# A change to a kernel

A Trainium2 kernel in raw Bass. Each change is traced through the code before it is run; then its result is given, and at the end why.

## The inputs

From the reference program:

~~~python
D_MODEL = 1024
BATCH = 1
SEQ = 1024
DEPTH = 1
HEAD_DIM = 64
BLOCK_Q = 128
NORM_EPS = 1e-6
NEG_INF = -1e30
ATTN_SCALE = HEAD_DIM ** -0.5
SWA_HEADS = 4
SWA_KV_HEADS = 2
SWA_GROUP = SWA_HEADS // SWA_KV_HEADS
SWA_WINDOW = 128
FOX_HEADS = 4
SB_HEADS = 4
DSA_HEADS = 4
IDX_HEADS = 4
IDX_DIM = 64
IDX_SCALE = IDX_DIM ** -0.5
DSA_TOPK_MAX = 256
T5_BUCKETS = 32
T5_MAX_DISTANCE = 128
T5_HEADS = SWA_HEADS + DSA_HEADS
N_BRANCHES = 4
BRANCH_WIDTH = 4 * HEAD_DIM
N_GROUPS = 4
EXPERTS_PER_GROUP = 8
N_EXPERTS = N_GROUPS * EXPERTS_PER_GROUP
EXPERT_FF = 512
TOP_K_IN_GROUP = 2
MOE_BLOCK = 128
IN_COLS = sum(IN_SPLITS)
kernel_name = 'hybrid_gated_swa_fox_stickbreak_dsa_hmoe'
_drawn_inputs = setup_inputs
def setup_inputs(seed: int = 0) -> dict:
    key = jax.random.key(seed)
    ks = jax.random.split(key, 17)
    f32 = jnp.float32
    nrm = lambda k, shp: jax.random.normal(k, shp, f32)
    return {
        'x': nrm(ks[0], (BATCH, SEQ, D_MODEL)),
        'norm_mix_g': 1.0 + 0.02 * nrm(ks[1], (DEPTH, D_MODEL)),
        'w_in': nrm(ks[2], (DEPTH, D_MODEL, IN_COLS)) * D_MODEL ** -0.5,
        'forget_bias': jax.random.uniform(ks[3], (DEPTH, FOX_HEADS), f32, 1.0, 5.0),
        'attn_sinks': 0.5 * nrm(ks[4], (DEPTH, SWA_HEADS)),
        'qk_gain': 1.0 + 0.02 * nrm(ks[5], (DEPTH, 3, 2, HEAD_DIM)),
        'w_branch': nrm(ks[6], (DEPTH, N_BRANCHES, BRANCH_WIDTH, D_MODEL)) * BRANCH_WIDTH ** -0.5,
        'w_out': nrm(ks[7], (DEPTH, D_MODEL, D_MODEL)) * D_MODEL ** -0.5,
        't5_table': 0.5 * nrm(ks[8], (T5_BUCKETS, T5_HEADS)),
        'norm_ffn_g': 1.0 + 0.02 * nrm(ks[9], (DEPTH, D_MODEL)),
        'w_router_group': nrm(ks[10], (DEPTH, D_MODEL, N_GROUPS)) * D_MODEL ** -0.5,
        'b_router_group': 0.01 * nrm(ks[11], (DEPTH, N_GROUPS)),
        'w_router_expert': nrm(ks[12], (DEPTH, D_MODEL, N_EXPERTS)) * D_MODEL ** -0.5,
        'b_router_expert': 0.01 * nrm(ks[13], (DEPTH, N_EXPERTS)),
        'w_expert_up': nrm(ks[14], (DEPTH, N_EXPERTS, D_MODEL, 2 * EXPERT_FF)) * D_MODEL ** -0.5,
        'w_expert_down': nrm(ks[15], (DEPTH, N_EXPERTS, EXPERT_FF, D_MODEL)) * EXPERT_FF ** -0.5,
    }
def setup_inputs(seed=0):
    import zlib
    import numpy as np
    out = dict(_drawn_inputs(seed))
    spreads = {}
    factors = {'attn_sinks': 200.0, 'qk_gain': 4.021, 'b_router_group': 10.437, 'b_router_expert': 3.004}
    for name, (base, spread) in spreads.items():
        noise = np.random.default_rng([zlib.crc32(name.encode()), seed]).standard_normal(out[name].shape)
        drawn = base * np.exp(spread * noise) if base else spread * noise
        out[name] = jnp.asarray(drawn.astype(out[name].dtype))
    for name, factor in factors.items():
        out[name] = (out[name] * factor).astype(out[name].dtype)
    return out
~~~

## The kernel

This version passes the check below. Parts that the changes do not touch are left out, as marked.

~~~python
from contextlib import ExitStack, contextmanager
import numpy as np
import concourse.bass as bass
from concourse import mybir
ALU = mybir.AluOpType
ACT = mybir.ActivationFunctionType
AX = mybir.AxisListType.X
F32 = mybir.dt.float32
FR = mybir.dt.float32r
BF16 = mybir.dt.bfloat16
I32 = mybir.dt.int32
U32 = mybir.dt.uint32
P = 128
D = 1024
T = 1024
KC = D // P
NT = T // P
HALF = 512
# ... lines 19 to 36 left out
GROUPS, PER_GROUP, EXPERTS, FF = 4, 8, 32, 512
MAX_BLOCKS = 48
SLOTS = (MAX_BLOCKS + 4) * P
PAIR, RING, RAW = 2, 4, 12
UP_PAIRS, DOWN_PAIRS = KC // PAIR, FF // P // PAIR
PAIRS = UP_PAIRS + DOWN_PAIRS
# ... lines 43 to 45 left out
    def sem(name):
        made.append(nc.alloc_semaphore(name))
        return made[-1]
# ... lines 49 to 51 left out
def multiply(pe, out, lhs, rhs, after_first=None):
    for k, ((a_hi, a_lo), (b_hi, b_lo)) in enumerate(zip(lhs, rhs)):
        pe.matmul(out, a_hi, b_hi, start=(k == 0), stop=False)
        pe.matmul(out, a_hi, b_lo, start=False, stop=False)
        last = pe.matmul(out, a_lo, b_hi, start=False, stop=(k == len(lhs) - 1))
        if k == 0 and after_first is not None:
            after_first()
    return last
# ... lines 60 to 63 left out
def build(nc, a, out):
# ... lines 65 to 73 left out
    otok = dram("otok", (T, D))
    h2d = dram("h2d", (T, D))
    slots = dram("slots", (SLOTS, 2), I32)
    with ExitStack() as top:
        ident = top.enter_context(nc.sbuf_tensor("ident", [P, P], F32))
        lg = top.enter_context(nc.sbuf_tensor("lg", [P, NT, 36], F32))
        with ExitStack() as mem:
            selm = mem.enter_context(nc.sbuf_tensor("selm", [P, sum(range(3, NT + 1)), P], F32))
            sel_at = {i: sum(range(3, i + 1)) for i in range(2, NT)}
            with ExitStack() as early:
                hT = [early.enter_context(nc.sbuf_tensor(f"hT{n}", [P, KC, T], FR)) for n in ("_hi", "_lo")]
# ... lines 85 to 89 left out
        with ExitStack() as mem:
            mergedT = mem.enter_context(nc.sbuf_tensor("mergedT", [P, KC, T], F32))
            w_out = mem.enter_context(nc.sbuf_tensor("w_out", [P, KC, D], F32))
# ... lines 93 to 96 left out
        ring = weight_ring(nc, top)
        route(nc, a, lg, eblk, pairs, slots, ring)
        experts(nc, a, ident, eblk, pairs, slots, h2d, out, ring)
def norm_input(nc, a, ident, hT):
    x = a["x"]
    with ExitStack() as c:
        sb = lambda n, s, d=F32: c.enter_context(nc.sbuf_tensor(n, s, d))
        sem = c.enter_context(semaphores(nc))
        xt = [sb(f"ni_x{s}", [P, D]) for s in range(2)]
        xn = [sb(f"ni_xn{s}", [P, D]) for s in range(2)]
        junk = [sb(f"ni_junk{s}", [P, D]) for s in range(2)]
# ... lines 108 to 112 left out
        pt = [c.enter_context(nc.psum_tensor(f"ni_pt{s}", [P, KC, P], F32)) for s in range(2)]
# ... lines 114 to 138 left out
        def _(act):
            act.preload_act_table_set("sqrt_and_others")
            with act.Fori(0, NT // 2) as it:
                for s in range(2):
# ... lines 143 to 145 left out
                    act.activation(sd[s][:, :], ss[s][:, :], ACT.Sqrt, scale=1.0 / D, bias=EPS).then_inc(rooted, 1)
        @block.vector
        def _(dve):
# ... lines 149 to 152 left out
            with dve.Fori(0, NT // 2) as it:
# ... lines 154 to 159 left out
                for s in range(2):
# ... lines 161 to 169 left out
                    dve.tensor_tensor(lo, hf[s][:, :, :], hi.bitcast(F32), ALU.subtract).then_inc(parted, 1)
        @block.tensor
        def _(pe):
            pe.sem_inc(turned, 2)
            pe.wait_ge(ident_done, 2)
            with pe.Fori(0, NT // 2) as it:
                for s in range(2):
                    pe.wait_ge(scaled, it * 2 + s + 1 + 2)
                    pe.wait_ge(stored, it * 2 + s + 1)
                    for k in range(KC):
                        last = pe.transpose(pt[s][:, k, :], xn[s][:, k * P:(k + 1) * P], ident[:, :])
                    last.then_inc(turned, 1)
def project(nc, a, hT, iw, qkh, qkl, vtok):
    outs = [t.rearrange("(c p) t -> c p t", p=P) for t in (qkh, qkl)]
    pieces = QK_CHUNKS + KC
    with ExitStack() as c:
        sb = lambda n, s, d=F32: c.enter_context(nc.sbuf_tensor(n, s, d))
        sem = c.enter_context(semaphores(nc))
        raw = [sb(f"pj_raw{s}", [P, KC * P]) for s in range(2)]
        wh = [sb(f"pj_wh{s}", [P, KC, P], FR) for s in range(2)]
        wl = [sb(f"pj_wl{s}", [P, KC, P], FR) for s in range(2)]
        vh = sb("pj_vh", [P, KC, V_PAD], FR)
        vl = sb("pj_vl", [P, KC, V_PAD], FR)
        gc = sb("pj_gain", [P, QK_CHUNKS])
        heads_mean = sb("pj_heads_mean", [P, P])
        sq = [sb(f"pj_sq{h}", [P, HALF]) for h in range(2)]
        sd = [sb(f"pj_sd{h}", [P, HALF]) for h in range(2)]
        rc = [sb(f"pj_rc{h}", [P, HALF]) for h in range(2)]
        ob = [sb(f"pj_out{s}", [P, T]) for s in range(2)]
        oh = [sb(f"pj_oh{s}", [P, T], FR) for s in range(2)]
        ol = [sb(f"pj_ol{s}", [P, T], FR) for s in range(2)]
        ps = [[c.enter_context(nc.psum_tensor(f"pj_ps{s}{h}", [P, HALF], F32)) for h in range(2)] for s in range(2)]
        nps = [c.enter_context(nc.psum_tensor(f"pj_nps{h}", [P, HALF], F32)) for h in range(2)]
        w_loaded = [sem(f"pj_w_loaded{s}") for s in range(2)]
        w_high = sem("pj_w_high")
        w_low = sem("pj_w_low")
# ... lines 206 to 221 left out
        def _(sp):
            def load(k, s):
                sp.wait_ge(w_low, k + 1)
                sp.dma_start(raw[s][:, :], a["w_qk"][bass.ds(k, 1)].rearrange("a p n -> p (a n)")).then_inc(w_loaded[s], 16)
            def load_v(k):
                sp.wait_ge(w_low, QK_CHUNKS + k + 1)
                sp.dma_start(raw[(k + 1) % 2][:, 0:V_PAD], a["w_v"][k]).then_inc(w_loaded[(k + 1) % 2], 16)
# ... lines 229 to 255 left out
        def _(pool):
            pool.sem_inc(w_low, 2)
# ... lines 258 to 261 left out
            def low(k, s):
                pool.wait_ge(w_high, k + 1)
                w3 = wh[s][:, :, :].rearrange("p k n -> p (k n)")
                pool.tensor_tensor(wl[s][:, :, :].rearrange("p k n -> p (k n)"), raw[s][:, :], w3.bitcast(F32),
                                   ALU.subtract).then_inc(w_low, 1)
            def low_v(k):
                pool.wait_ge(w_high, QK_CHUNKS + k + 1)
                pool.tensor_tensor(vl[:, k, :], raw[(k + 1) % 2][:, 0:V_PAD], vh[:, k, :].bitcast(F32),
                                   ALU.subtract).then_inc(w_low, 1)
# ... lines 271 to 280 left out
        def _(act):
            act.preload_act_table_set("sqrt_and_others")
            def high(k, s):
                act.wait_ge(w_loaded[s], loads(k, s))
                act.wait_ge(multiplied, k * 2 + 2)
                act.activation(wh[s][:, :, :], raw[s][:, :].rearrange("p (k n) -> p k n", k=KC), ACT.Copy).then_inc(w_high, 1)
            def high_v(k):
                act.wait_ge(w_loaded[(k + 1) % 2], 16 * ((QK_CHUNKS + k) // 2 + 1))
                act.activation(vh[:, k, :], raw[(k + 1) % 2][:, 0:V_PAD], ACT.Copy).then_inc(w_high, 1)
            def loads(k, s):
                return (k - s) * 8 + 16
            def next_high(it, s):
                act.wait_ge(w_loaded[s], it * 16 + 32)
                act.wait_ge(multiplied, (it * 2 + s) * 2 + 2 + 4)
                act.activation(wh[s][:, :, :], raw[s][:, :].rearrange("p (k n) -> p k n", k=KC), ACT.Copy).then_inc(w_high, 1)
# ... lines 296 to 316 left out
        def _(dve):
# ... lines 318 to 326 left out
            def out_parts(k, s):
# ... lines 328 to 331 left out
                dve.tensor_tensor(ol[s][:, :], ob[s][:, :], oh[s][:, :].bitcast(F32), ALU.subtract).then_inc(o_low, 1)
            with dve.Fori(0, NORMED // 2) as it:
                for s in range(2):
                    for h in range(2):
# ... lines 336 to 340 left out
                        dve.scalar_tensor_tensor(ob[s][:, h * HALF:(h + 1) * HALF], ps[s][h][:, :],
# ... lines 342 to 344 left out
            def plain(k, s):
                for h in range(2):
# ... lines 347 to 349 left out
                    dve.tensor_scalar(ob[s][:, h * HALF:(h + 1) * HALF], ps[s][h][:, :], gc[:, bass.ds(k, 1)], None,
# ... lines 351 to 356 left out
            for t in range(NT):
# ... lines 358 to 365 left out
                dve.tensor_copy(ob[s][:, 0:HALF], ps[s][0][:, :]).then_inc(evacuated, 1)
                dve.wait_ge(multiplied, k * 2 + 2 + 4)
                dve.tensor_copy(ob[s][:, HALF:V_COLS], ps[s][1][:, 0:V_COLS - HALF]).then_inc(evacuated, 1)
# ... lines 369 to 371 left out
        def _(pe):
# ... lines 373 to 381 left out
            def chunk(k, s, between=None):
                pe.wait_ge(w_low, k + 1 + 2)
                for h in range(2):
                    pe.wait_ge(evacuated, k * 2 + h + 1)
                    cols = slice(h * HALF, (h + 1) * HALF)
                    multiply(pe, ps[s][h][:, :], [(wh[s][:, q, :], wl[s][:, q, :]) for q in range(KC)],
                             [(hT[0][:, q, cols], hT[1][:, q, cols]) for q in range(KC)],
# ... lines 389 to 398 left out
            pe.wait_ge(w_low, pieces + 2)
            for t in range(NT):
                k = QK_CHUNKS + t
                rows = slice(t * P, (t + 1) * P)
                for h, (f, n) in enumerate(((0, HALF), (HALF, V_PAD - HALF))):
# ... lines 404 to 406 left out
def select_and_gate(nc, a, hT, iw, selm, sel_at, qkh, qkl, gatesT, crow, t5line, t5tile):
    with ExitStack() as c:
        sb = lambda n, s, d=F32: c.enter_context(nc.sbuf_tensor(n, s, d))
        sem = c.enter_context(semaphores(nc))
        iq = sb("sg_iq", [P, NH, T], FR)
        ik = sb("sg_ik", [P, 2, T], FR)
# ... lines 413 to 415 left out
        fhl = sb("sg_fhl", [NH, 2, T], FR)
        neg = sb("sg_neg", [NH, 2, T], FR)
        one = sb("sg_one", [NH, T], FR)
# ... lines 419 to 428 left out
        raw = [sb(f"sg_raw{s}", [P, KC * P]) for s in range(2)]
        wh = [sb(f"sg_wh{s}", [P, KC, P], FR) for s in range(2)]
        wl = [sb(f"sg_wl{s}", [P, KC, P], FR) for s in range(2)]
        go = [sb(f"sg_go{s}", [P, T]) for s in range(2)]
        si = [c.enter_context(nc.psum_tensor(f"sg_si{s}", [P, T], F32)) for s in range(2)]
        gp = [[c.enter_context(nc.psum_tensor(f"sg_gp{s}{h}", [P, HALF], F32)) for h in range(2)] for s in range(2)]
# ... lines 435 to 454 left out
        w_high = sem("sg_w_high")
        w_low = sem("sg_w_low")
# ... lines 457 to 462 left out
        def _(sp):
# ... lines 464 to 468 left out
            for part, qk in enumerate((qkh, qkl)):
                rows = slice(part * HD, (part + 1) * HD)
# ... lines 471 to 473 left out
            def load(k, s):
                sp.dma_start(raw[s][:, :], a["w_gate"][k].rearrange("a p n -> p (a n)")).then_inc(w_loaded[s], 16)
# ... lines 476 to 481 left out
            with sp.Fori(0, n // 2 - 1) as it:
                for s in range(2):
                    sp.wait_ge(w_low, it * 2 + s + 1)
# ... lines 485 to 490 left out
        def _(pool):
# ... lines 492 to 513 left out
            with pool.Fori(0, 2 * KC) as it:
                for s in range(2):
                    pool.wait_ge(w_high, it * 2 + s + 1)
                    w2 = wh[s][:, :, :].rearrange("p k n -> p (k n)")
                    pool.tensor_tensor(wl[s][:, :, :].rearrange("p k n -> p (k n)"), raw[s][:, :], w2.bitcast(F32),
                                       ALU.subtract).then_inc(w_low, 1)
# ... lines 520 to 522 left out
        def _(act):
# ... lines 524 to 536 left out
            def high(s, loads, used):
                act.wait_ge(w_loaded[s], loads)
                act.wait_ge(gated, used)
                act.activation(wh[s][:, :, :], raw[s][:, :].rearrange("p (k n) -> p k n", k=KC), ACT.Copy).then_inc(w_high, 1)
            def sigmoid(k, s, stores):
                for h in range(2):
# ... lines 543 to 545 left out
                    act.activation(go[s][:, h * HALF:(h + 1) * HALF], gp[s][h][:, :], ACT.Sigmoid).then_inc(sigmoided, 1)
# ... lines 547 to 556 left out
        def _(dve):
# ... lines 558 to 569 left out
            dve.tensor_tensor(fb[:, :], fb[:, :], fa[:, :], ALU.subtract).then_inc(f_dve, 1)
# ... lines 571 to 575 left out
            dve.tensor_tensor(fhl[:, 1, :], fg[:, :], f32(fhl[:, 0, :]), ALU.subtract).then_inc(f_dve, 1)
# ... lines 577 to 622 left out
        def _(pe):
# ... lines 624 to 630 left out
            for u, (i, h) in enumerate(units):
                if u >= 2:
                    pe.wait_ge(rectified, u - 1)
                for f in range(0, (i + 1) * P, HALF):
                    n = min(HALF, (i + 1) * P - f)
                    for part in range(2):
                        last = pe.matmul(si[u % 2][:, f:f + n], iq[:, h, i * P:(i + 1) * P], ik[:, part, f:f + n],
                                         start=(part == 0), stop=(part == 1))
                last.then_inc(scored, 1)
# ... lines 640 to 645 left out
            with pe.Fori(0, 2 * KC) as it:
                for s in range(2):
                    pe.wait_ge(w_low, it * 2 + s + 1)
                    for h in range(2):
                        pe.wait_ge(sigmoided, it * 4 + s * 2 + h + 1)
                        cols = slice(h * HALF, (h + 1) * HALF)
                        multiply(pe, gp[s][h][:, :], [(wh[s][:, q, :], wl[s][:, q, :]) for q in range(KC)],
                                 [(hT[0][:, q, cols], hT[1][:, q, cols]) for q in range(KC)]).then_inc(gated, 1)
class Chain:
    def __init__(self, sem, per_iteration):
        self.sem, self.per, self.n = sem, per_iteration, 0
# ... lines 657 to 661 left out
def attention(nc, a, ident, selm, sel_at, qkh, qkl, vtok, crow, t5tile, otok):
    with ExitStack() as c:
        sb = lambda n, s, d=F32: c.enter_context(nc.sbuf_tensor(n, s, d))
        sem = c.enter_context(semaphores(nc))
        m = dict(
# ... lines 667 to 680 left out
            s_ps=[c.enter_context(nc.psum_tensor(f"at_sps{s}", [P, T], F32)) for s in range(2)],
            t_ps=[c.enter_context(nc.psum_tensor(f"at_tps{s}", [P, 4, P], F32)) for s in range(2)],
            o_ps=[c.enter_context(nc.psum_tensor(f"at_ops{s}", [P, HALF], F32)) for s in range(2)],
        )
        sets = [dict(
            q=[sb(f"at_q{n}{s}", [P, T], FR) for s in range(2)],
            kh=[sb(f"at_kh{n}{s}", [P, T], FR) for s in range(2)],
            kl=[sb(f"at_kl{n}{s}", [P, T], FR) for s in range(2)],
            qc=[sb(f"at_qc{n}{s}", [P, T], FR) for s in range(2)] if n == 0 else None,
# ... lines 690 to 721 left out
        def load(sp, kind, h, s):
# ... lines 723 to 727 left out
            for half in range(2):
                rows = slice(half * HD, (half + 1) * HD)
# ... lines 730 to 754 left out
def mixer(nc, kind, next_kind, m, ident, selm, sel_at, load, qk_loaded, v_loaded, otok):
# ... lines 756 to 769 left out
    with ExitStack() as c:
        new = c.enter_context(semaphores(nc))
        sem = lambda n: new(f"{kind}_{n}")
# ... lines 773 to 786 left out
        def copy_turned(engine, it, u):
            for g in range(first_group[u], first_group[u + 1]):
# ... lines 789 to 793 left out
                if act_turns:
                    ins = engine.activation(dst, src, ACT.Copy)
# ... lines 796 to 864 left out
        def _(dve):
# ... lines 866 to 877 left out
            def shape(it, u):
# ... lines 879 to 891 left out
                if kind == "sb":
                    dve.wait_ge(soft, it * N + u + 1)
                    chain.did(dve.scalar_tensor_tensor(m["sp"][:, 0:W], S[:, 0:W], 0.0, t[u % 2][:, 0:W],
                                                       ALU.max, ALU.add))
# ... lines 896 to 901 left out
                    dve.tensor_tensor(X[:, 0:W], S[:, 0:W], X[:, 0:W], ALU.subtract).then_inc(shaped, 1)
# ... lines 903 to 950 left out
        def _(pe):
# ... lines 952 to 956 left out
            def score(it, u):
# ... lines 958 to 963 left out
                products = ((m["q"][s], m["kh"][s]), (m["qc" if kind == "fox" else "q"][s], m["kl"][s]))
                for f in range(0, W, HALF):
                    n = min(HALF, W - f)
# ... lines 967 to 971 left out
                    for j, (q, k) in enumerate(products):
                        last = pe.matmul(m["s_ps"][u % 2][:, f:f + n], q[:, i * P:(i + 1) * P], k[:, k0 + f:k0 + f + n],
                                         start=(j == 0 and not masked), stop=(j == 1), skip_group_check=masked)
                last.then_inc(logits, 1)
            def turn(it, u):
                pe.wait_ge(weighed, it * N + u + 1 + 2)
                for g in range(first_group[u], first_group[u + 1]):
                    _, b, n = groups[g]
                    pe.wait_ge(copied, it * NG + g + 1)
                    for j in range(n):
                        last = pe.transpose(m["t_ps"][g % 2][:, j, :], x[u % 2][:, (b + j) * P:(b + j + 1) * P],
                                            ident[:, :])
                    last.then_inc(turned, 1)
            def apply(it, u):
# ... lines 986 to 991 left out
                for j, kb in enumerate(ks):
                    last = pe.matmul(m["o_ps"][u % 2][:, 0:P], m["pT"][u % 2][:, j, :], m["v"][s][:, kb, :],
                                     start=(j == 0), stop=(j == len(ks) - 1))
                last.then_inc(summed, 1)
# ... lines 996 to 1004 left out
def merge(nc, a, ident, otok, gatesT, mergedT, w_out):
    with ExitStack() as c:
        sb = lambda n, s, d=F32: c.enter_context(nc.sbuf_tensor(n, s, d))
        sem = c.enter_context(semaphores(nc))
        ot = [sb(f"mg_ot{s}", [P, D]) for s in range(2)]
        oh = sb("mg_oh", [P, KC, T], FR)
        ol = sb("mg_ol", [P, KC, T], FR)
        raw = [sb(f"mg_raw{s}", [P, 4 * 2 * P]) for s in range(2)]
        wh = [sb(f"mg_wh{s}", [P, 4 * 2, P], FR) for s in range(2)]
        wl = [sb(f"mg_wl{s}", [P, 4 * 2, P], FR) for s in range(2)]
        gt = [sb(f"mg_g{s}", [P, 4, T]) for s in range(2)]
        tmp = [sb(f"mg_tmp{s}", [P, HALF]) for s in range(2)]
        pt = [c.enter_context(nc.psum_tensor(f"mg_pt{s}", [P, KC, P], F32)) for s in range(2)]
        ps = [c.enter_context(nc.psum_tensor(f"mg_ps{s}", [P, HALF], F32)) for s in range(4)]
# ... lines 1019 to 1024 left out
        w_high = sem("mg_w_high")
        w_low = sem("mg_w_low")
# ... lines 1027 to 1033 left out
        def _(sp):
            def load_w(k, s):
                sp.dma_start(raw[s][:, :], a["w_br"][k].rearrange("a p n -> p (a n)")).then_inc(w_loaded[s], 16)
# ... lines 1037 to 1047 left out
            with sp.Fori(0, KC // 2 - 1) as it:
                for s in range(2):
                    sp.wait_ge(w_low, it * 2 + s + 1)
# ... lines 1051 to 1055 left out
        def _(pool):
            with pool.Fori(0, KC // 2) as it:
                for s in range(2):
                    pool.wait_ge(w_high, it * 2 + s + 1)
                    w2 = wh[s][:, :, :].rearrange("p k n -> p (k n)")
                    pool.tensor_tensor(wl[s][:, :, :].rearrange("p k n -> p (k n)"), raw[s][:, :], w2.bitcast(F32),
                                       ALU.subtract).then_inc(w_low, 1)
        @block.scalar
        def _(act):
            act.sem_inc(o_high, 1)
            with act.Fori(0, NT // 2) as it:
                for s in range(2):
                    act.wait_ge(turned, it * 2 + s + 1 + 2)
                    act.wait_ge(o_high, it * 2 + s + 1)
                    act.activation(oh[:, :, bass.ds((it * 2 + s) * P, P)], pt[s][:, :, :], ACT.Copy).then_inc(o_high, 1)
            with act.Fori(0, KC // 2) as it:
                for s in range(2):
                    act.wait_ge(w_loaded[s], it * 16 + 16)
                    act.wait_ge(multiplied, it * 16 + s * 8 + 8)
                    act.activation(wh[s][:, :, :], raw[s][:, :].rearrange("p (k n) -> p k n", n=P), ACT.Copy).then_inc(w_high, 1)
        @block.vector
        def _(dve):
            dve.sem_inc(gated, 4)
            dve.sem_inc(o_low, 2)
            with dve.Fori(0, NT // 2) as it:
                for s in range(2):
                    cols = bass.ds((it * 2 + s) * P, P)
                    dve.wait_ge(o_high, it * 2 + s + 1 + 1)
                    dve.tensor_tensor(ol[:, :, cols], pt[s][:, :, :], oh[:, :, cols].bitcast(F32),
                                      ALU.subtract).then_inc(o_low, 1)
            with dve.Fori(0, KC // 2) as it:
                for s in range(2):
                    dve.wait_ge(g_loaded[s], it * 16 + 16)
                    for b in range(4):
                        for h in range(2):
                            n = b * 2 + h
                            na = (b - 1) * 2 + h
                            cols = slice(h * HALF, (h + 1) * HALF)
                            mt = mergedT[:, bass.ds(it * 2 + s, 1), cols].rearrange("p a t -> p (a t)")
                            dve.wait_ge(multiplied, it * 16 + s * 8 + n + 1 + 16)
                            if b == 0:
                                dve.tensor_tensor(mt, ps[n % 4][:, :], gt[s][:, b, cols], ALU.mult).then_inc(gated, 1)
# ... lines 1098 to 1100 left out
                            dve.tensor_tensor(tmp[h][:, :], ps[n % 4][:, :], gt[s][:, b, cols], ALU.mult).then_inc(gated, 1)
# ... lines 1102 to 1104 left out
        def _(pe):
            pe.sem_inc(turned, 2)
            pe.sem_inc(multiplied, 16)
            with pe.Fori(0, NT // 2) as it:
                for s in range(2):
                    pe.wait_ge(o_loaded[s], it * 16 + 16)
                    pe.wait_ge(o_low, it * 2 + s + 1)
                    for k in range(KC):
                        last = pe.transpose(pt[s][:, k, :], ot[s][:, k * P:(k + 1) * P], ident[:, :])
                    last.then_inc(turned, 1)
            pe.wait_ge(o_low, NT + 2)
            with pe.Fori(0, KC // 2) as it:
                for s in range(2):
                    pe.wait_ge(w_low, it * 2 + s + 1)
                    for b in range(4):
                        for h in range(2):
                            n = b * 2 + h
                            cols = slice(h * HALF, (h + 1) * HALF)
                            pe.wait_ge(gated, it * 16 + s * 8 + n + 1)
                            multiply(pe, ps[n % 4][:, :], [(wh[s][:, 2 * b + k, :], wl[s][:, 2 * b + k, :]) for k in range(2)],
                                     [(oh[:, 2 * b + k, cols], ol[:, 2 * b + k, cols]) for k in range(2)]).then_inc(multiplied, 1)
def output_and_router(nc, a, ident, lg, mergedT, w_out, out, h2d):
    x = a["x"]
    with ExitStack() as c:
        sb = lambda n, s, d=F32: c.enter_context(nc.sbuf_tensor(n, s, d))
        sem = c.enter_context(semaphores(nc))
        wh = sb("or_wh", [P, KC, D], FR)
        wl = sb("or_wl", [P, KC, D], FR)
        wr = sb("or_wr", [P, KC, P])
        br = sb("or_br", [P, 36])
        g = sb("or_g", [P, D])
        mh = [sb(f"or_mh{s}", [P, KC, P], FR) for s in range(2)]
        ml = [sb(f"or_ml{s}", [P, KC, P], FR) for s in range(2)]
        xt = [sb(f"or_x{s}", [P, D]) for s in range(2)]
        x2 = [sb(f"or_x2{s}", [P, D]) for s in range(2)]
        h2 = [sb(f"or_h2{s}", [P, D]) for s in range(2)]
        hT = [sb(f"or_hT{s}", [P, KC, P]) for s in range(2)]
        junk = sb("or_junk", [P, D])
# ... lines 1143 to 1145 left out
        yp = [c.enter_context(nc.psum_tensor(f"or_yp{s}", [P, D], F32)) for s in range(2)]
        tp = c.enter_context(nc.psum_tensor("or_tp", [P, KC, P], F32))
        lp = [c.enter_context(nc.psum_tensor(f"or_lp{s}", [P, HALF], F32)) for s in range(2)]
        small_loaded = sem("or_small_loaded")
        w_high = sem("or_w_high")
        w_low = sem("or_w_low")
# ... lines 1152 to 1170 left out
        def _(sp):
# ... lines 1172 to 1185 left out
            sp.dma_start(g[:, :], a["norm_ffn_g"].to_broadcast([P, D])).then_inc(small_loaded, 16)
# ... lines 1187 to 1194 left out
        def _(act):
            act.preload_act_table_set("sqrt_and_others")
            for k in range(KC):
                act.activation(wh[:, k, :], w_out[:, k, :], ACT.Copy).then_inc(w_high, 1)
            def root(it):
                for s in range(2):
# ... lines 1201 to 1203 left out
                    act.activation(sd[s][:, :], ss[s][:, :], ACT.Sqrt, scale=1.0 / D, bias=EPS).then_inc(rooted, 1)
            def copy(it):
                for s in range(2):
                    act.wait_ge(turned, it * 2 + s + 1 + 2)
                    act.wait_ge(routed, it * 2 + s + 1)
                    act.activation(hT[s][:, :, :], tp[:, :, :], ACT.Copy).then_inc(copied, 1)
# ... lines 1210 to 1215 left out
        def _(dve):
# ... lines 1217 to 1222 left out
            def parts(it, s):
# ... lines 1224 to 1226 left out
                dve.tensor_tensor(ml[s][:, :, :], tile, mh[s][:, :, :].bitcast(F32), ALU.subtract).then_inc(m_low, 1)
            def add(it, s):
# ... lines 1229 to 1231 left out
                dve.tensor_tensor(x2[s][:, :], yp[s][:, :], xt[s][:, :], ALU.add).then_inc(summed, 1)
# ... lines 1233 to 1248 left out
            for k in range(KC):
                dve.wait_ge(w_high, k + 1)
                dve.tensor_tensor(wl[:, k, :], w_out[:, k, :], wh[:, k, :].bitcast(F32), ALU.subtract).then_inc(w_low, 1)
            dve.wait_ge(small_loaded, 48)
            def step(it, last=False):
                for s in range(2):
                    dve.wait_ge(multiplied, it * 2 + s + 1)
                    if not last:
# ... lines 1257 to 1263 left out
            step(n_it - 1, last=True)
# ... lines 1265 to 1267 left out
        def _(pe):
# ... lines 1269 to 1271 left out
            def product(it, first=False):
                for s in range(2):
                    pe.wait_ge(m_low, it * 2 + s + 1)
                    pe.wait_ge(summed, it * 2 + s + 1)
                    for k in range(KC):
                        if first and s == 0:
                            pe.wait_ge(w_low, k + 1)
                        for h in range(2):
                            out, cols = yp[s][:, h * HALF:(h + 1) * HALF], slice(h * HALF, (h + 1) * HALF)
                            pe.matmul(out, mh[s][:, k, :], wh[:, k, cols], start=(k == 0), stop=False)
                            pe.matmul(out, mh[s][:, k, :], wl[:, k, cols], start=False, stop=False)
                            last = pe.matmul(out, ml[s][:, k, :], wh[:, k, cols], start=False, stop=(k == KC - 1))
                    last.then_inc(multiplied, 1)
            def finish(it):
                for s in range(2):
                    pe.wait_ge(normed, it * 2 + s + 1 + 2)
                    pe.wait_ge(copied, it * 2 + s + 1)
                    for k in range(KC):
                        last = pe.transpose(tp[:, k, :], h2[s][:, k * P:(k + 1) * P], ident[:, :])
                    last.then_inc(turned, 1)
                for s in range(2):
                    pe.wait_ge(copied, it * 2 + s + 1 + 1)
                    pe.wait_ge(logged, it * 2 + s + 1)
                    for k in range(KC):
                        last = pe.matmul(lp[s][:, 0:P], hT[s][:, k, :], wr[:, k, :], start=(k == 0), stop=(k == KC - 1))
                    last.then_inc(routed, 1)
# ... lines 1298 to 1300 left out
                product(it + 1)
                finish(it)
            finish(n_it - 1)
class WeightRing:
    def __init__(self, nc, c, sem):
        sb = lambda n, s, d=F32: c.enter_context(nc.sbuf_tensor(n, s, d))
        self.raw = [sb(f"ex_raw{g}", [P, PAIR, D]) for g in range(RAW)]
        self.wh = [sb(f"ex_wh{r}", [P, PAIR, D], FR) for r in range(RING)]
        self.wl = [sb(f"ex_wl{r}", [P, PAIR, D], FR) for r in range(RING)]
        self.w_loaded = [sem(f"ex_w_loaded{g}") for g in range(RAW)]
        self.w_high = sem("ex_w_high")
        self.w_low = sem("ex_w_low")
        self.used = sem("ex_used")
FIRST = 2
IN_ROUTE = (2, 3, 4, 5)
def weight_ring(nc, top):
    return WeightRing(nc, top, top.enter_context(semaphores(nc)))
def load_pair(sp, a, ring, slot, e, j):
    view = a["w_expert_up" if j < UP_PAIRS else "w_expert_down"].rearrange("e (k p) f -> e p k f", p=P)
# ... lines 1320 to 1330 stand in the diff
        sem = c.enter_context(semaphores(nc))
        E8 = [P, NT, PER_GROUP]
        rank4 = sb("rt_rank4", [P, GROUPS])
        rank8 = sb("rt_rank8", [P, PER_GROUP])
        gs = sb("rt_gs", [P, NT, GROUPS])
        gsc = sb("rt_gsc", [P, NT, GROUPS])
        goh = sb("rt_goh", [P, NT, GROUPS])
        m1 = sb("rt_m1", [P, NT, 1])
        m2 = sb("rt_m2", [P, NT, 1])
        gsum = sb("rt_gsum", [P, NT, 1])
        pg = sb("rt_pg", [P, NT, 1])
        ein = sb("rt_ein", E8)
        etmp = sb("rt_etmp", E8)
        esc = sb("rt_esc", E8)
        eoh = [sb(f"rt_eoh{k}", E8) for k in range(2)]
        ratio = sb("rt_ratio", [P, NT, 1])
        rsum = sb("rt_rsum", [P, NT, 1])
        rinv = sb("rt_rinv", [P, NT, 1])
        full = [sb(f"rt_full{k}", [P, NT, EXPERTS]) for k in range(2)]
        both = sb("rt_both", [P, NT, EXPERTS], BF16)
        ones = sb("rt_ones", [P, P], BF16)
        before = sb("rt_before", [P, P], BF16)
# ... lines 1353 to 1358 left out
        slot = sb("rt_slot", [P, NT, EXPERTS])
# ... lines 1360 to 1383 left out
        def _(sp):
            for n in IN_ROUTE:
                load_pair(sp, a, ring, n, 0, n - FIRST)
            for j in range(UP_PAIRS, PAIRS):
                load_pair(sp, a, ring, PAIRS + j, 0, j)
        @block.vector
        def _(dve):
# ... lines 1391 to 1402 left out
            step(dve.tensor_tensor(gs[:, :, :], g, bc(m1[:, :, :], G4), ALU.subtract))
# ... lines 1404 to 1424 left out
            step(dve.tensor_tensor(ratio[:, :, :], m2[:, :, :], ratio[:, :, :], ALU.subtract))
# ... lines 1426 to 1447 left out
            step(dve.tensor_tensor(base[:, :], bend[:, :], nblk[:, :], ALU.subtract))
            step(dve.tensor_scalar(base[:, :], base[:, :], float(P), None, ALU.mult))
            step(dve.tensor_tensor(slot[:, :, :], ranks[:, :, :], prefix[:, 0:NT, :], ALU.add))
            step(dve.tensor_tensor(slot[:, :, :], slot[:, :, :], base[:, :].unsqueeze(1).to_broadcast([P, NT, EXPERTS]), ALU.add))
            for k in range(2):
                step(dve.tensor_tensor(prod[:, :, :], full[k][:, :, :], slot[:, :, :], ALU.mult))
# ... lines 1454 to 1466 left out
            dve.sem_inc(ring.w_low, FIRST)
            for p in IN_ROUTE:
                dve.wait_ge(ring.w_high, p + 1)
                split_low(dve, ring, p, p % RING)
        @block.scalar
        def _(act):
# ... lines 1473 to 1476 left out
            act.sem_inc(ring.w_high, FIRST)
            for p in IN_ROUTE:
                act.wait_ge(ring.w_loaded[p], 16)
                split_high(act, ring, p, p % RING)
        @block.tensor
        def _(pe):
            pe.sem_inc(ring.used, FIRST)
# ... lines 1484 to 1489 left out
        def _(pool):
# ... lines 1491 to 1514 left out
            pool.sem_inc(ring.w_loaded[0], 16)
            pool.sem_inc(ring.w_loaded[1], 16)
            pool.wait_ge(emptied, 16)
            pool.wait_ge(consts, 11)
            pool.wait_ge(d, marks["pos"])
            for q in range(2):
                for t in range(NT):
                    pool.indirect_dma_start(slots[:, :], bass.IndirectOffsetOnAxis(ap=pos[q][:, t:t + 1], axis=0),
                                            entry[:, q, t, :], None).then_inc(scattered, 16)
            pool.wait_ge(scattered, 16 * 2 * NT)
def experts(nc, a, ident, eblk, pairs, slots, h2d, out, ring):
    with ExitStack() as c:
        sb = lambda n, s, d=F32: c.enter_context(nc.sbuf_tensor(n, s, d))
        sem = c.enter_context(semaphores(nc))
        FC = FF // P
        wh, wl = ring.wh, ring.wl
        w_loaded, w_high, w_low, used = ring.w_loaded, ring.w_high, ring.w_low, ring.used
        ids_x = [sb(f"ex_ids_x{s}", [P, 2], I32) for s in range(2)]
        ids_o = [sb(f"ex_ids_o{s}", [P, 2], I32) for s in range(2)]
        xg = [sb(f"ex_xg{s}", [P, D]) for s in range(2)]
        xa = [sb(f"ex_xa{s}", [P, D]) for s in range(2)]
        xh = [sb(f"ex_xh{s}", [P, KC, P], FR) for s in range(2)]
# ... lines 1537 to 1544 stand in the diff
        ap_ = c.enter_context(nc.psum_tensor("ex_ap", [P, FC, P], F32))
        yp = c.enter_context(nc.psum_tensor("ex_yp", [P, D], F32))
        cleared = sem("ex_cleared")
        ids_x_loaded = [sem(f"ex_ids_x_loaded{s}") for s in range(2)]
        ids_o_loaded = [sem(f"ex_ids_o_loaded{s}") for s in range(2)]
        gathered = [sem(f"ex_gathered{s}") for s in range(2)]
        fetched = [sem(f"ex_fetched{s}") for s in range(2)]
        scattered = [sem(f"ex_scattered{s}") for s in range(2)]
        wait_carrier = sem("ex_wait_carrier")
        x_turned = sem("ex_x_turned")
        x_high = sem("ex_x_high")
        x_low = sem("ex_x_low")
        g_made = sem("ex_g_made")
        silu_done = sem("ex_silu_done")
        act_made = sem("ex_act_made")
# ... lines 1560 to 1565 stand in the diff
        sv = slots.rearrange("(b p) a -> b p a", p=P)
        trips = lambda eng: eng.value_load(pairs[0:1, 0:1], min_val=EXPERTS // 2 - 1, max_val=MAX_BLOCKS // 2 - 1)
        position = lambda b, j: (b + 1) * PAIRS + j
        place = lambda s, j: ((s + 1) % 2 * PAIRS + j) % RAW
        SKIPPED = UP_PAIRS
        @block.sync
        def _(sp):
            n = trips(sp)
            expert = lambda b: sp.value_load(eblk[0:1, bass.ds(b, 1)], min_val=0, max_val=EXPERTS - 1)
            e = expert(1)
            for j in range(UP_PAIRS):
                load_pair(sp, a, ring, place(0, j), e, j)
            def step(b, s):
                e = expert(b + 1)
# ... lines 1580 to 1593 stand in the diff
            n = trips(pool)
            rows = dict(bounds_check=T - 1, oob_is_err=False)
            def load_ids(tile, b, loaded):
                pool.dma_start(tile[:, :], sv[bass.ds(b, 1)].rearrange("a p n -> p (a n)")).then_inc(loaded, 16)
            def gather(s, loads):
                pool.wait_ge(ids_x_loaded[s], loads)
                pool.sem_inc(wait_carrier, 1)
                pool.indirect_dma_start(xg[s][:, :], None, h2d[:, :],
                                        bass.IndirectOffsetOnAxis(ap=ids_x[s][:, 0:1], axis=0), **rows).then_inc(gathered[s], 16)
            def fetch(s, loads):
                pool.wait_ge(ids_o_loaded[s], loads)
                pool.sem_inc(wait_carrier, 1)
                pool.indirect_dma_start(xa[s][:, :], None, out[:, :],
                                        bass.IndirectOffsetOnAxis(ap=ids_o[s][:, 0:1], axis=0), **rows).then_inc(fetched[s], 16)
            def scatter(b, s):
                pool.wait_ge(added, b + 2)
                pool.sem_inc(wait_carrier, 1)
                pool.indirect_dma_start(out[:, :], bass.IndirectOffsetOnAxis(ap=ids_o[s][:, 0:1], axis=0),
                                        xa[s][:, :], None, **rows).then_inc(scattered[s], 16)
# ... lines 1613 to 1644 left out
                    pool.sem_inc(wait_carrier, 1)
                    load_ids(ids_x[1 - s], b + 5, ids_x_loaded[1 - s])
                    next_fetch(b, s, it)
                    scatter(b, s)
            next_fetch(n * 2, 0, n)
            scatter(n * 2, 0)
            scatter(n * 2 + 1, 1)
            for s in range(2):
                pool.wait_ge(scattered[s], n * 16 + 16 + 16 * s)
                pool.sem_inc(wait_carrier, 1)
                pool.wait_ge(gathered[s], n * 16 + 32)
                pool.sem_inc(wait_carrier, 1)
            pool.wait_ge(ids_x_loaded[0], n * 16 + 48)
            pool.sem_inc(wait_carrier, 1)
        @block.scalar
        def _(act):
            n = trips(act)
            act.preload_act_table_set("silu_and_others")
# ... lines 1663 to 1669 stand in the diff
                act.wait_ge(x_turned, b + 1)
                act.activation(xh[s][:, :, :], xp[:, :, :], ACT.Copy).then_inc(x_high, 1)
            def silu(b):
                act.wait_ge(g_made, b + 1)
# ... lines 1674 to 1680 stand in the diff
            silu(0)
            high(0, 0, 1, 16)
            high(0, 0, 2, 16)
            with act.Fori(0, n) as it:
                for s in range(2):
                    b = it * 2 + s
                    high(b, s, 3, loads(it, s))
                    a_hi(b)
                    high(b, s, 4, loads(it, s))
                    high(b, s, 5, loads(it, s))
                    x_hi(b + 2, s)
                    high(b + 1, 1 - s, 0, loads(it + s, 1 - s))
                    silu(b + 1)
                    high(b + 1, 1 - s, 1, loads(it + s, 1 - s))
                    high(b + 1, 1 - s, 2, loads(it + s, 1 - s))
            high(n * 2, 0, 3, loads(n, 0))
            a_hi(n * 2)
            high(n * 2, 0, 4, loads(n, 0))
            high(n * 2, 0, 5, loads(n, 0))
            silu(n * 2 + 1)
# ... lines 1701 to 1707 stand in the diff
            n = trips(dve)
            dve.sem_inc(added, 1)
            for tile in (*xg, *xa):
# ... lines 1711 to 1717 stand in the diff
            def gate_up(b, last_up):
                dve.wait_ge(silu_done, b + 1)
                dve.wait_ge(used, last_up)
# ... lines 1721 to 1727 stand in the diff
                dve.scalar_tensor_tensor(xa[s][:, :], yp[:, :], ids_o[s][:, 1:2].bitcast(F32), xa[s][:, :],
                                         ALU.mult, ALU.add).then_inc(added, 1)
            x_lo(0, 0)
            x_lo(1, 1)
            low(0, 0, 0)
            gate_up(0, position(0, 0))
            low(0, 0, 1)
            low(0, 0, 2)
            with dve.Fori(0, n) as it:
                for s in range(2):
                    b = it * 2 + s
                    low(b, s, 3)
                    a_lo(b)
                    low(b, s, 4)
                    low(b, s, 5)
                    x_lo(b + 2, s)
                    low(b + 1, 1 - s, 0)
                    gate_up(b + 1, position(b, UP_PAIRS))
                    low(b + 1, 1 - s, 1)
                    low(b + 1, 1 - s, 2)
                    add(b, s, it, position(b, PAIRS))
            low(n * 2, 0, 3)
            a_lo(n * 2)
            low(n * 2, 0, 4)
            low(n * 2, 0, 5)
            gate_up(n * 2 + 1, position(n * 2, UP_PAIRS))
            add(n * 2, 0, n, position(n * 2, PAIRS))
            for j in range(UP_PAIRS, PAIRS):
                low(n * 2 + 1, 1, j, SKIPPED)
            a_lo(n * 2 + 1)
            add(n * 2 + 1, 1, n, position(n * 2 + 1, PAIRS) - SKIPPED)
        @block.tensor
        def _(pe):
            n = trips(pe)
            def turn_x(b, s, gathers):
                pe.wait_ge(gathered[s], gathers)
                if not isinstance(b, int) or b > 0:
                    pe.wait_ge(x_low, b)
# ... lines 1766 to 1774 stand in the diff
                        cols = slice(h * HALF, (h + 1) * HALF)
                        pe.matmul(bank, hi[:, k, :], wh[r][:, i, cols], start=(k == 0), stop=False)
                        pe.matmul(bank, hi[:, k, :], wl[r][:, i, cols], start=False, stop=False)
# ... lines 1778 to 1784 stand in the diff
                    pe.wait_ge(act_made, b)
                for j in range(UP_PAIRS):
                    pe.wait_ge(w_low, first + j + 1)
                    products((r0 + j) % RING, (gp[:, :], upp[:, :]), (xh[s], xl[s]), j * PAIR, j, j == UP_PAIRS - 1, g_made)
                    if j == 1 and between is not None:
                        between()
            def down(b, s, skipped=0):
                pe.wait_ge(a_low, b + 1)
# ... lines 1793 to 1799 stand in the diff
                    last = pe.transpose(ap_[:, k, :], act_[:, k * P:(k + 1) * P], ident[:, :])
                last.then_inc(a_turned, 1)
            turn_x(0, 0, 16)
            up(0, 0, FIRST, FIRST, lambda: turn_x(1, 1, 16))
            turn_a(0)
            with pe.Fori(0, n) as it:
                for s in range(2):
                    b = it * 2 + s
                    up(b + 1, 1 - s, position(b, 0), place(s, 0), lambda: turn_x(b + 2, s, it * 16 + 32))
                    down(b, s)
                    turn_a(b + 1)
            up(n * 2 + 1, 1, position(n * 2, 0), place(0, 0))
            down(n * 2, 0)
            turn_a(n * 2 + 1)
            down(n * 2 + 1, 1, SKIPPED)
def lay_out(inputs):
    offs = np.cumsum([0, 256, 128, 128, 256, 256, 256, 4, 256, 256, 256, 256, 64, 64, 256, 64, 4, 4096])
    (a_q, a_k, a_v, f_q, f_k, f_v, f_g, s_q, s_k, s_v, d_q, d_k, d_v, i_q, i_k, i_w, gates) = offs[:-1]
    w = np.asarray(inputs["w_in"])[0]
    rows = lambda m: np.ascontiguousarray(m.reshape(-1, P, m.shape[-1]).transpose(1, 0, 2))
    zeros = lambda n: np.zeros((D, n), w.dtype)
    cols = [w[:, a_q:a_q + 384], w[:, f_q:f_q + 512], w[:, d_q:d_q + 320], zeros(64), w[:, i_q:i_q + 320],
            w[:, f_g:f_g + 4], zeros(60), w[:, s_q:s_q + 512]]
    w_qk = np.concatenate(cols, 1).reshape(KC, P, QK_CHUNKS, P).transpose(2, 1, 0, 3).reshape(QK_CHUNKS, P, KC * P)
# ... lines 1824 to 1846 left out
    arrays = {
        "x": np.asarray(inputs["x"]).reshape(NT, P, D),
# ... lines 1849 to 1854 left out
        "norm_ffn_g": np.asarray(inputs["norm_ffn_g"]).reshape(1, D),
# ... lines 1856 to 1860 left out
def kernel(**inputs):
# ... lines 1862 to 1867 left out
    out = nc.dram_tensor("out_x", (T, D), F32, kind="ExternalOutput").ap()
    build(nc, a, out)
    r = run_bass_kernel_spmd(nc, [{f"in_{n}": v for n, v in arrays.items()}], core_ids=[0])
    return r.results[0]["out_x"].reshape(1, T, D)
~~~

## The check

Each version is built for the chip and then run in the instruction-level simulator with its race detector on. The run must end, and the outputs must be finite and agree with the reference within bounds. A version can fail by a data race, a semaphore race, a deadlock, NaN or inf, wrong values, a read of memory that it has not written, or a refusal by the build. The simulator fills memory that was never written with NaN and refuses most reads of bytes that still belong to an earlier tile.

## Change 1, to the kernel above

~~~diff
--- before.py
+++ after.py
@@ -1320,11 +1320,13 @@
     k = (j if j < UP_PAIRS else j - UP_PAIRS) * PAIR
     src = view[e] if isinstance(e, int) else view[bass.ds(e, 1)].rearrange("a p k f -> p (a k) f")
     sp.dma_start(ring.raw[slot][:, :, :], src[:, k:k + PAIR, :]).then_inc(ring.w_loaded[slot], 16)
-def split_high(act, ring, slot, r):
-    act.activation(ring.wh[r][:, :, :], ring.raw[slot][:, :, :], ACT.Copy).then_inc(ring.w_high, 1)
-def split_low(dve, ring, slot, r):
-    dve.tensor_tensor(ring.wl[r][:, :, :], ring.raw[slot][:, :, :], ring.wh[r][:, :, :].bitcast(F32),
+def split_high(act, ring, slot, r, n=PAIR):
+    act.activation(ring.wh[r][:, 0:n, :], ring.raw[slot][:, 0:n, :], ACT.Copy).then_inc(ring.w_high, 1)
+def split_low(dve, ring, slot, r, n=PAIR):
+    dve.tensor_tensor(ring.wl[r][:, 0:n, :], ring.raw[slot][:, 0:n, :], ring.wh[r][:, 0:n, :].bitcast(F32),
                       ALU.subtract).then_inc(ring.w_low, 1)
+def in_parts(j):
+    return PAIR - 1 if j == PAIRS - 1 else PAIR
 def route(nc, a, lg, eblk, pairs, slots, ring):
     with ExitStack() as c:
         sb = lambda n, s, d=F32: c.enter_context(nc.sbuf_tensor(n, s, d))
@@ -1537,8 +1539,9 @@
         xl = [sb(f"ex_xl{s}", [P, KC, P], FR) for s in range(2)]
         gl = sb("ex_gl", [P, FF])
         act_ = sb("ex_act", [P, FF])
-        ah = sb("ex_ah", [P, FC, P], FR)
-        al = sb("ex_al", [P, FC, P], FR)
+        ah = sb("ex_ah", [P, FC - 1, P], FR)
+        al = sb("ex_al", [P, FC - 1, P], FR)
+        af = sb("ex_af", [P, P])
         xp = c.enter_context(nc.psum_tensor("ex_xp", [P, KC, P], F32))
         gp = c.enter_context(nc.psum_tensor("ex_gp", [P, FF], F32))
         upp = c.enter_context(nc.psum_tensor("ex_upp", [P, FF], F32))
@@ -1560,6 +1563,7 @@
         a_turned = sem("ex_a_turned")
         a_high = sem("ex_a_high")
         a_low = sem("ex_a_low")
+        a_whole = sem("ex_a_whole")
         added = sem("ex_added")
         nobody = sem("ex_nobody")
         block = c.enter_context(nc.Block())
@@ -1580,14 +1584,14 @@
                 for j in range(PAIRS):
                     if j == UP_PAIRS:
                         e = expert(b)
-                    sp.wait_ge(w_low, position(b, j) - RAW + 1)
+                    sp.wait_ge(used if j == PAIRS - 1 else w_low, position(b, j) - RAW + 1)
                     load_pair(sp, a, ring, place(s, j), e, j)
             with sp.Fori(0, n) as it:
                 step(it * 2 + 1, 1)
                 step(it * 2 + 2, 0)
             e = expert(n * 2 + 1)
             for j in range(UP_PAIRS, PAIRS):
-                sp.wait_ge(w_low, position(n * 2 + 1, j) - RAW + 1)
+                sp.wait_ge(used if j == PAIRS - 1 else w_low, position(n * 2 + 1, j) - RAW + 1)
                 load_pair(sp, a, ring, place(1, j), e, j)
         @block.gpsimd
         def _(pool):
@@ -1663,7 +1667,7 @@
             def high(b, s, j, loads):
                 act.wait_ge(w_loaded[place(s, j)], loads)
                 act.wait_ge(used, position(b, j) - RING + 1)
-                split_high(act, ring, place(s, j), place(s, j) % RING)
+                split_high(act, ring, place(s, j), place(s, j) % RING, in_parts(j))
             def loads(it, s):
                 return it * 16 + 16 + 16 * s
             def x_hi(b, s):
@@ -1674,7 +1678,8 @@
                 act.activation(gl[:, :], gp[:, :], ACT.Silu).then_inc(silu_done, 1)
             def a_hi(b):
                 act.wait_ge(a_turned, b + 1)
-                act.activation(ah[:, :, :], ap_[:, :, :], ACT.Copy).then_inc(a_high, 1)
+                act.activation(ah[:, :, :], ap_[:, 0:FC - 1, :], ACT.Copy).then_inc(a_high, 1)
+                act.activation(af[:, :], ap_[:, FC - 1, :], ACT.Copy).then_inc(a_whole, 1)
             x_hi(0, 0)
             x_hi(1, 1)
             high(0, 0, 0, 16)
@@ -1701,7 +1706,7 @@
             for j in range(UP_PAIRS, PAIRS):
                 act.wait_ge(w_loaded[place(1, j)], loads(n, 1))
                 act.wait_ge(used, position(n * 2, j))
-                split_high(act, ring, place(1, j), place(1, j) % RING)
+                split_high(act, ring, place(1, j), place(1, j) % RING, in_parts(j))
             a_hi(n * 2 + 1)
         @block.vector
         def _(dve):
@@ -1711,7 +1716,7 @@
                 dve.memset(tile[:, :], 0.0).then_inc(cleared, 1)
             def low(b, s, j, skipped=0):
                 dve.wait_ge(w_high, position(b, j) + 1 - skipped)
-                split_low(dve, ring, place(s, j), place(s, j) % RING)
+                split_low(dve, ring, place(s, j), place(s, j) % RING, in_parts(j))
             def x_lo(b, s):
                 dve.wait_ge(x_high, b + 1)
                 dve.tensor_tensor(xl[s][:, :, :], xp[:, :, :], xh[s][:, :, :].bitcast(F32), ALU.subtract).then_inc(x_low, 1)
@@ -1721,7 +1726,7 @@
                 dve.tensor_tensor(act_[:, :], upp[:, :], gl[:, :], ALU.mult).then_inc(act_made, 1)
             def a_lo(b):
                 dve.wait_ge(a_high, b + 1)
-                dve.tensor_tensor(al[:, :, :], ap_[:, :, :], ah[:, :, :].bitcast(F32), ALU.subtract).then_inc(a_low, 1)
+                dve.tensor_tensor(al[:, :, :], ap_[:, 0:FC - 1, :], ah[:, :, :].bitcast(F32), ALU.subtract).then_inc(a_low, 1)
             def add(b, s, it, last_down):
                 dve.wait_ge(fetched[s], it * 16 + 16)
                 dve.wait_ge(used, last_down)
@@ -1766,9 +1771,14 @@
                 for k in range(KC):
                     last = pe.transpose(xp[:, k, :], xg[s][:, k * P:(k + 1) * P], ident[:, :])
                 last.then_inc(x_turned, 1)
+            def whole_product(slot):
+                for h in range(2):
+                    cols = slice(h * HALF, (h + 1) * HALF)
+                    last = pe.matmul(yp[:, cols], af[:, :], ring.raw[slot][:, PAIR - 1, cols], start=False, stop=True)
+                last.then_inc(used, 1)
             def products(r, banks, left, k0, j, last_pair, made=None):
                 hi, lo = left
-                for i in range(PAIR):
+                for i in range(in_parts(j)):
                     k = k0 + i
                     final = last_pair and i == PAIR - 1
                     for h, bank in enumerate(banks):
@@ -1778,7 +1788,8 @@
                         last = pe.matmul(bank, lo[:, k, :], wh[r][:, i, cols], start=False, stop=final)
                         if final and made is not None and h == 0:
                             last.then_inc(made, 1)
-                last.then_inc(used, 1)
+                if j < PAIRS - 1:
+                    last.then_inc(used, 1)
             def up(b, s, first, r0, between=None):
                 pe.wait_ge(x_low, b + 1)
                 if not isinstance(b, int) or b > 0:
@@ -1793,7 +1804,9 @@
                 pe.wait_ge(added, b + 1)
                 for j in range(UP_PAIRS, PAIRS):
                     pe.wait_ge(w_low, position(b, j) + 1 - skipped)
-                    products(place(s, j) % RING, (yp[:, 0:HALF], yp[:, HALF:D]), (ah, al), (j - UP_PAIRS) * PAIR, j, j == PAIRS - 1)
+                    products(place(s, j) % RING, (yp[:, 0:HALF], yp[:, HALF:D]), (ah, al), (j - UP_PAIRS) * PAIR, j, False)
+                pe.wait_ge(a_whole, b + 1)
+                whole_product(place(s, PAIRS - 1))
             def turn_a(b):
                 pe.wait_ge(act_made, b + 1)
                 for k in range(FC):
~~~

### Trace

1. The diff in order:
   - `split_high`/`split_low` gain `n`, slicing `wh`, `wl` and `raw` to `0:n`. `in_parts(j)` gives 1 for j == 5 and 2 otherwise.
   - `ah`, `al` shrink to FC-1 = 3 chunks, and `af` [P, P] F32 is new.
   - Semaphore `a_whole` is new.
   - The SP load for j == 5 waits on `used` instead of `w_low`, in `step` and in the tail.
   - `high`, the ACT tail and `low` pass `in_parts(j)`.
   - `a_hi` becomes two ACT reads of PSUM `ap_`, and `a_lo` reads chunks 0 to 2 of `ap_`.
   - `whole_product` is new: F32 matmuls of `af` with `raw` into `yp`, incrementing `used`.
   - `products` loops over `in_parts(j)` and increments `used` only for j < 5.
   - `down` passes `last_pair=False`, waits `a_whole`, then calls `whole_product`.

2. Counts of `used`. PAIRS = 6, UP_PAIRS = 4, PAIR = 2, RING = 4, RAW = 12. Block 0's up pairs hold positions 2 to 5. The first loop trip covers `up(1)` at 6 to 9 and `down(0)` at 10 and 11. `products` increments for j = 4, skips j = 5, and `whole_product` increments once there, so `used` still reaches p + 1 after position p. `gate_up` waits `position(b, UP_PAIRS)`, 10 for b = 0, which is met after position 9. `add` waits `position(b, PAIRS)`, 12, met only after `whole_product`. In the final block the skip of four remains in `position(n * 2 + 1, PAIRS) - SKIPPED`. The counts agree.

3. Can a raw slot be overwritten while PE still reads it? `position(b, 5) - RAW + 1` for b = 1 is 17 - 11 = 6. Slot 5's earlier user is position 5, finished when `used` is 6. For b = 2 it is 23 - 11 = 12, and slot 11's earlier user is position 11, whose last reader is `whole_product(11)`; its increment makes `used` 12. A middle trip b = 5 gives 41 - 11 = 30, and position 29 is again a j = 5 pair. The tail uses the same formula with `place(1, 5)` = 5. Closed by `last.then_inc(used, 1)` in `whole_product`.

4. Does the later wait make a cycle? SP at position 23 stops until PE ends position 11. PE needs the pairs at 6 to 9, loaded before `step(1, 1)`, and those at 10 and 11, loaded in `route`. ACT reaches pair 11 after `high` waits `used` >= 8, which `up(1)` supplies. `down(0)` waits `added` >= 1, given by `dve.sem_inc(added, 1)`. At b = 1, SP needs `used` = 6 from `up(0)`, whose weights are already split. No wait points forward.

5. Are the new reads of written bytes? For j = 5, `products` uses only i = 0, so `wh[r][:, 0]` and `wl[r][:, 0]`, which the split writes. Its left index is k = 2, inside the three chunks of `ah` and `al`. `raw[slot][:, 1, :]` is filled by the same DMA as row 0. ACT waits the full `w_loaded` count before splitting, DVE waits ACT's `w_high`, and PE waits DVE's `w_low`, so the DMA precedes `whole_product`. `af` is written before `a_whole` rises, and PE has `pe.wait_ge(a_whole, b + 1)`.

6. Is the arithmetic right? For j = 5, `load_pair` takes k = 2, so row 1 of the pair is FF chunk 3. `af` holds `ap_[:, 3, :]`, FF on partitions and tokens along the row, the correct stationary layout. The product adds into `yp` with `start=False`, into the groups that k = 0 opened. Each half is 512 fp32, one bank. Chunk 3 is an F32 product in place of three split products, so the sum is the same quantity. `stop` comes only from `whole_product`; the Trainium skill says `last_mm` has no observable effect on hardware.

7. Operand legality: `af` and `raw` are both F32 in SBUF, the output is F32 PSUM, and the passing `lp` product is also F32 by F32. `ah[:, :, :]` and `ap_[:, 0:FC - 1, :]` have equal shapes. SBUF shrinks by 1024 bytes and grows by 512 per partition.

8. Can `af` be overwritten early? `a_hi(b + 1)` waits `a_turned` >= b + 2, incremented by `turn_a(b + 1)`, which PE issues after `down(b)`. The TensorE page of the Trainium skill says matmuls start and complete in order, so `whole_product(b)` has finished. The same order, with `a_low` and `a_whole` waited in `down(b)`, keeps the next transposes out of `ap_` until both its readers are done.

9. Are the readers of `ap_` ordered against each other? `ap_` is [P, 4, P] F32, 4 × 128 × 4 = 2048 bytes, exactly one bank. Previously ACT made one read of it with `.then_inc(a_high, 1)`, and DVE read after that. Now ACT runs:
   `act.activation(ah[:, :, :], ap_[:, 0:FC - 1, :], ACT.Copy).then_inc(a_high, 1)`
   `act.activation(af[:, :], ap_[:, FC - 1, :], ACT.Copy).then_inc(a_whole, 1)`
   For b = 0, `a_high` becomes 1 when the first read ends. DVE passes `dve.wait_ge(a_high, b + 1)` and reads `ap_[:, 0:FC - 1, :]`, while ACT goes straight to its second read. `a_whole` is waited only by PE, never by DVE, and ACT waits on nothing from DVE between the two reads.

10. Does it matter that both are reads of disjoint columns? The PSUM page of the Trainium skill says a ScalarE read and a VectorE read of one bank and quadrant at the same time raise `PSUM_COLLISION`, disjoint columns included, and that the colliding readers mostly get wrong data. Both reads span all 128 partitions, so every quadrant is shared. The release of DVE falls exactly where ACT's second read starts, so the two reads can overlap. The remaining doubt is whether the detector counts a read against a read, since no byte is written by either.

11. Does some other line order them? DVE may arrive late: before `a_lo(b)` it runs `low(b, s, 3)`, which waits on `w_high` from ACT's `high(b, s, 3)`, issued before `a_hi(b)`. DVE can therefore already stand at the `a_high` wait. Nothing printed orders the two reads. The analogous `x_hi`/`x_lo` pair has a single ACT read that ends before DVE's, so it does not share the defect.

12. Weighing: the `used` counts, raw reuse, `af` lifetime, values, shapes and space close. The one fault is the unordered sharing of `ap_`'s bank by ACT's `af` copy and DVE's `a_lo`, first met at block 0. The forecast is a PSUM bank conflict, with real doubt because it is a read against a read. If that is not counted, the version should pass.

Verdict before the run: it fails with a data race (chance of passing: 45 in 100).

### Result

The version failed with a data race.

~~~text
PsumBankConflict: PSUM bank conflict (core 0): DVE READ(ex_ap) and the earlier Activation READ(ex_ap) both use PSUM bank 4, partitions 0-31, and nothing orders them: the earlier instruction is Activation instruction #651 and engine DVE is only synchronized with Activation instructions through #650.
Prior Instruction I-8368 : ACT Activation out=[dt.float32@ex_af_set:[[128, 128], [1, 128]]] in=[dt.float32@ex_ap_set+384:[[512, 128], [1, 128]], 0, 1, 0] func=ActivationFunctionType.Copy  update:S[ex_a_whole]++1
Current Instruction I-8543 : DVE TensorTensor wait:S[ex_a_high]>=R[DVE_tmp_8534] out=[dt.float32r@ex_al_set:[[384, 128], [1, 384]]] in=[dt.float32@ex_ap_set:[[512, 128], [1, 384]], dt.float32@ex_ah_set:[[384, 128], [1, 384]]] op=AluOpType.subtract  update:S[ex_a_low]++1
~~~

## Trying a fix

Step 9 found it: Activation #651 is the `af` copy (`ex_ap_set+384`, raising `ex_a_whole`). `a_lo` waits only for `ex_a_high`, raised by #650, and reads the same bank 4. DVE must also wait for `a_whole`; `ah` still needs the `a_high` wait.

~~~diff
--- before.py
+++ after.py
@@ -1727,4 +1727,5 @@
             def a_lo(b):
                 dve.wait_ge(a_high, b + 1)
+                dve.wait_ge(a_whole, b + 1)
                 dve.tensor_tensor(al[:, :, :], ap_[:, 0:FC - 1, :], ah[:, :, :].bitcast(F32), ALU.subtract).then_inc(a_low, 1)
             def add(b, s, it, last_down):
~~~

`a_whole` rises once per block, so `b + 1` is reached exactly when block `b`'s second read of `ap_` has ended; DVE is then ordered after both. ACT's `af` copy waits on nothing from DVE beyond what `a_hi` already needs, so no cycle appears. No space is added. The remaining risk is a second fault hidden behind block 0, perhaps in the float32 accumulation into `yp`; its counts and reuse appear sound. Chance of passing: 88 in 100.

The patched version passed the check.

The run confirms that the added wait on `a_whole` orders `a_lo` behind ScalarE's second read of `ap_`; the patched version was not run on a chip. It cures the fault and keeps the whole change, giving up only the overlap of `a_lo` with the `af` copy. "`ah` still needs the `a_high` wait" is false: `a_whole` rises later on ScalarE's strict FIFO queue, so that wait is redundant but harmless.

## Why change 1 failed

The deciding rule is in the message and on the PSUM page that step 10 cites: two engines may not use one bank and quadrant unordered, reads against reads included. Before the change, the single ScalarE read of `ap_` carried `a_high`, which protected `a_lo`. That page measured an error and mostly wrong data for colliding readers, so a run on a chip would be harmed where the reads overlap.

The trace in hindsight. The forecast of a failure was right, by the right cause. Step 9 decided it, step 10 supplied the one-bank rule and step 11 found no other ordering line. Recounted and holding: `used` targets 6, 12 and 30 (17, 23 and 41, less 11), ACT's wait of 8 for position 11, one 2048-byte bank, and 1024 bytes saved against 512 added. The result settles the doubt left in steps 10 and 12: a read against a read does count. The patched version leaves the `used` counts, raw reuse, `af` lifetime and arithmetic of steps 2 to 8 untouched, and it passed the check, so no second fault showed behind the first.

To carry over. When one engine's access to a PSUM tile is split in two, check that each part is ordered, one way or the other, against every other engine's access to the same bank and quadrant, even if all accesses are reads of disjoint columns.
